# A change to a kernel

A Trainium2 kernel in raw Bass. Each change is traced through the code before it is run; then its result is given, and at the end why.

## The inputs

From the reference program:

~~~python
D_MODEL = 1024
BATCH = 1
SEQ = 256
DEPTH = 2
DEC_BATCH = 8
DEC_SEQ = 8
PAST_LEN = 2048
PAGE_SIZE = 128
A_HEADS = 8
A_HEAD_DIM = 64
A_WIDTH = A_HEADS * A_HEAD_DIM
DECAY_LORA = 64
AAA_LORA = 64
GATE_LORA = 128
A_PROJ = 3 * A_WIDTH + DECAY_LORA + AAA_LORA + GATE_LORA
B_BLOCKS = 8
B_WIDTH = 512
B_BLOCK = B_WIDTH // B_BLOCKS
CONV_W = 4
LRU_C = 8.0
C_HEADS = 4
C_KDIM = 128
C_VDIM = 128
C_KWIDTH = C_HEADS * C_KDIM
C_WIDTH = C_HEADS * C_VDIM
CHUNK = 64
N_IN = A_PROJ + 2 * B_WIDTH + 2 * C_KWIDTH + 2 * C_WIDTH + 3 * D_MODEL
D_FF = 2816
RMS_EPS = 1e-6
GN_EPS = 64e-5
kernel_name = 'hybrid_rwkv7_rglru_hgrn2_decode_step'
~~~

The reference program's inputs, by name, type and shape:

~~~text
x_prompt: float32 [1, 256, 1024]
x_sample: float32 [8, 8, 1024]
state_rwkv: float32 [2, 8, 8, 64, 64]
state_shift: float32 [2, 8, 1792]
state_lru: float32 [2, 8, 512]
state_conv: float32 [2, 8, 3, 512]
state_hgrn: float32 [2, 8, 4, 128, 128]
ffn1_pre_g: float32 [2, 1024]
ffn1_post_g: float32 [2, 1024]
ffn1_wg: float32 [2, 1024, 2816]
ffn1_wu: float32 [2, 1024, 2816]
ffn1_wd: float32 [2, 2816, 1024]
mix_pre_g: float32 [2, 1024]
mix_post_g: float32 [2, 1024]
w_in: float32 [2, 1024, 7936]
rwkv_mu: float32 [2, 1792]
rwkv_w0: float32 [2, 512]
rwkv_w2: float32 [2, 64, 512]
rwkv_a0: float32 [2, 512]
rwkv_a2: float32 [2, 64, 512]
rwkv_g2: float32 [2, 128, 512]
rwkv_k_k: float32 [2, 512]
rwkv_k_a: float32 [2, 512]
rwkv_r_k: float32 [2, 8, 64]
rwkv_ln_g: float32 [2, 512]
rwkv_ln_b: float32 [2, 512]
lru_conv_w: float32 [2, 4, 512]
lru_conv_b: float32 [2, 512]
lru_wa: float32 [2, 8, 64, 64]
lru_ba: float32 [2, 512]
lru_wx: float32 [2, 8, 64, 64]
lru_bx: float32 [2, 512]
lru_lam: float32 [2, 512]
hgrn_lb_logits: float32 [2, 512]
hgrn_norm_g: float32 [2, 512]
proj_a: float32 [2, 512, 1024]
proj_b: float32 [2, 512, 1024]
proj_c: float32 [2, 512, 1024]
w_out: float32 [2, 1024, 1024]
ffn2_pre_g: float32 [2, 1024]
ffn2_post_g: float32 [2, 1024]
ffn2_wg: float32 [2, 1024, 2816]
ffn2_wu: float32 [2, 1024, 2816]
ffn2_wd: float32 [2, 2816, 1024]
~~~

## The kernel

This version passes the check below. Parts that the changes do not touch are left out, as marked.

~~~python
from contextlib import ExitStack
import numpy as np
import concourse.bass as bass
from concourse import mybir
F32 = mybir.dt.float32
U32 = mybir.dt.uint32
ALU = mybir.AluOpType
ACT = mybir.ActivationFunctionType
AX = mybir.AxisListType
P = 128
D = 1024
KD = D // P
L = 2
TP = 256
NB = 8
TS = 8
T = TP + NB * TS
DFF = 2816
KF = DFF // P
CH = 64
NCH = T // CH
HP = 4
BLK = 2048
EPS = 1e-6
GN_EPS = 64e-5
EM05 = float(np.exp(-0.5))
B_F1, B_A, B_B, B_C, B_G0, B_G1, B_PROJ, B_OUT, B_F2, NBLK = 0, 34, 42, 46, 54, 58, 66, 72, 76, 110
Q_F1, Q_A, Q_B, Q_C, Q_G0, Q_G1, Q_PROJ, Q_OUT, Q_F2, NPAIR = 0, 26, 34, 38, 46, 50, 58, 70, 74, 100
PARAMS = [("ffn1_pre_g", 8), ("ffn1_post_g", 8), ("mix_pre_g", 8), ("mix_post_g", 8), ("ffn2_pre_g", 8),
          ("ffn2_post_g", 8), ("rwkv_mu", 14), ("rwkv_w0", 4), ("rwkv_a0", 4), ("rwkv_k_k", 4), ("rwkv_k_a", 4),
          ("rwkv_r_k", 4), ("rwkv_ln_g", 4), ("rwkv_ln_b", 4), ("lru_conv_w", 16), ("lru_conv_b", 4),
          ("lru_ba", 4), ("lru_bx", 4), ("lru_lam", 4), ("hgrn_norm_g", 4)]
PCOL = {}
# ... lines 34 to 37 left out
NPARAM = _n
# ... lines 39 to 64 left out
CONST_AT = constants()[1]
NCONST = sum(w for _, w in CONST_AT.values())
def trunk(nc, xT, wstream, smallw, params, logits, consts, st_shift, st_rwkv, st_lru, st_conv, st_hgrn,
          yT, o_shift, o_rwkv, o_lru, o_conv, o_hgrn):
    ctx = ExitStack()
    with ctx:
        def sb(name, *shape):
            return ctx.enter_context(nc.sbuf_tensor(name, [P, *shape], F32))
        def sem(name):
            return ctx.enter_context(nc.semaphore(name))
        cst = sb("cst", NCONST)
        def const(name, *shape):
            a, w = CONST_AT[name]
            v = cst[:, a:a + w]
            return v.rearrange("p (a b) -> p a b", a=shape[0]) if shape else v
        ident, ones, blk, istack = const("ident"), const("ones"), const("blk"), const("istack")
        mask_p, mask_s, level = const("mask_p"), const("mask_s"), const("level", 7)
        mask_b, seg_a, seg_b = const("mask_b"), const("seg_a"), const("seg_b")
        x = sb("x", KD, T)
        u = sb("u", KD, T)
        ho = sb("ho", KD, T)
        sq = sb("sq", KD, T)
        rt = sb("rt", T)
        rs = sb("rs", T)
        raw = [sb(f"raw{i}", BLK) for i in range(2)]
        sw = sb("sw", 4, 512)
        prm = sb("prm", NPARAM)
        lg = sb("lg", L, 4)
# ... lines 93 to 95 left out
        E = sb("E", 5, NCH, P)
        YE = sb("YE", NCH, P)
        epst = sb("epst", 2)
        pair = sb("pair", 6, T)
        zs = sb("zs", NCH, P)
        btok = sb("btok", NCH, P)
        ktok = sb("ktok", NCH, P)
        vtok = sb("vtok", NCH, CH)
        st = sb("st", NCH, CH)
        stg = sb("stg", CH)
        pn = sb("pn", CH)
# ... lines 107 to 116 left out
        conv_in = sb("conv_in", 4, NB, 3)
        conv_out = sb("conv_out", 4, NB + 1, 3)
        spc = sb("spc", 6, 4)
        ov = sb("ov", 64, T)
        hff, gs = ov[:, 0:KF, :], ov[:, KF:KF + 2, :]
        gate, pbc, oa, lo = ov[:, 0:24, :], ov[:, 24:48, :], ov[:, 48:52, :], ov[:, 52:64, :]
        ob, oc = pbc[:, 0:4, :], pbc[:, 8:12, :]
        pa = gate[:, 0:14, :]
# ... lines 125 to 129 left out
        def chunks(v):
            return v.rearrange("p (c s) -> p c s", c=NCH)
# ... lines 132 to 134 left out
        def streams(v):
            return v.rearrange("p (b v) -> p b v", b=NB)
# ... lines 137 to 148 left out
        XPW = 3 + TP + NB * (3 + TS)
        xp = pair[:, :, :].rearrange("p a t -> p (a t)")[:, 0:4 * XPW].rearrange("p (k n) -> p k n", k=4)
        xc, lr, li, la = sq[:, 0:4, :], sq[:, 4:8, :], ho[:, 0:4, :], ho[:, 4:8, :]
        lth, lb_, lge = lo[:, 0:4, :], lo[:, 4:8, :], lo[:, 8:12, :]
        merged = sq
        dps = ctx.enter_context(nc.psum_tensor("dps", [P, 4, 512], F32))
        mx = ctx.enter_context(nc.psum_tensor("mx", [P, 4, 512], F32))
        mx01 = mx[:, 0:2, :].rearrange("p b n -> p (b n)")
        mx23 = mx[:, 2:4, :].rearrange("p b n -> p (b n)")
        names = """const_loaded x_loaded prm_loaded shift_loaded lru_loaded ss_loaded hs_loaded
        block_done proj_half x_new sq_ready sum_done rt_ready u_ready silu_ready h_ready
        lgexp_in lgexp_out zero_ready eps_ready pa_ready pbc_ready lora_in_ready lora_act_ready lora_done lora_ready
        kk0_ready kksq_ready kn_done norm_ready rkr_ready rk_done cum_ready cumm_ready gam_ready xs_ready ve_ready
        e_ready abq_done abq_ready tok_done tok_ready ao_ready z_done z_ready pt_done t_ready
# ... lines 163 to 170 left out
        S = {n: sem(n) for n in names}
        w_loaded = [sem("w_loaded0"), sem("w_loaded1")]
        pair_free = [sem("pair_free0"), sem("pair_free1")]
        def pcol(name, i, n=1):
            a = PCOL[name]
            return prm[:, a + i:a + i + n] if isinstance(i, int) else prm[:, bass.ds(i + a, n)]
        def tiles_at(t, i, n):
            return t[:, i:i + n, :] if isinstance(i, int) else t[:, bass.ds(i, n), :]
        def tile_at(t, i):
            return t[:, i, :] if isinstance(i, int) else t[:, bass.ds(i, 1), :].rearrange("p a t -> p (a t)")
        def wait_block(eng, l, j):
            eng.wait_ge(S["block_done"], l * NBLK + (j + 3))
        def wait_apart(eng, name, value):
            value = eng.to_reg(value)
            eng.wait_ge(S["const_loaded"], 32)
            eng.wait_ge(S[name], value)
        block = ctx.enter_context(nc.Block())
        @block.sync
        def _(sp):
            sp.dma_start(x[:, :, :], xT).then_inc(S["x_loaded"], 16)
            with sp.Fori(0, L * NBLK // 2) as i:
                for s in range(2):
                    sp.wait_ge(S["block_done"], i * 2 + (s + 1))
                    sp.dma_start(raw[s][:, :], wstream[bass.ds(i * 2 + s, 1), :, :]
                                 .rearrange("a p n -> (a p) n")).then_inc(w_loaded[s], 16)
            sp.wait_ge(S["x_new"], 3 * L + 1)
            sp.dma_start(yT, x[:, :, :]).then_inc(S["y_stored"], 16)
            sp.wait_ge(S["y_stored"], 16)
        @block.gpsimd
        def _(pool):
            pool.dma_start(cst[:, :], consts).then_inc(S["const_loaded"], 16)
            pool.dma_start(lg[:, :, :], logits).then_inc(S["const_loaded"], 16)
            for free in ("shift_free", "lru_free", "ss_free", "hs_free"):
                pool.sem_inc(S[free], 1)
            pool.memset(E[:, :, :, :], 0.0).then_inc(S["zero_ready"], 1)
            pool.memset(YE[:, :, :], 0.0).then_inc(S["zero_ready"], 1)
            def lay(t, l):
                return t[bass.ds(l, 1)]
            with pool.Fori(0, L) as l:
                wait_apart(pool, "x_new", l * 3 + 1)
                pool.dma_start(prm[:, :], lay(params, l).rearrange("a p n -> (a p) n")).then_inc(S["prm_loaded"], 16)
                pool.dma_start(sw[:, :, :], lay(smallw, l).rearrange("a p k n -> (a p) k n"))\
                    .then_inc(S["prm_loaded"], 16)
                pool.dma_start(shift_in[:, :, :], lay(st_shift, l).rearrange("a p k n -> (a p) k n"))\
                    .then_inc(S["shift_loaded"], 16)
                pool.dma_start(lru_in[:, :, :], lay(st_lru, l).rearrange("a p k n -> (a p) k n"))\
                    .then_inc(S["lru_loaded"], 16)
                pool.dma_start(conv_in[:, :, :, :].rearrange("p k b n -> p k (b n)"),
                               lay(st_conv, l).rearrange("a p k n -> (a p) k n")).then_inc(S["lru_loaded"], 16)
                wait_apart(pool, "shift_out_ready", l + 1)
                pool.dma_start(lay(o_shift, l).rearrange("a p k n -> (a p) k n"), shift_out[:, :, :])\
                    .then_inc(S["shift_stored"], 16)
                pool.wait_ge(S["shift_stored"], l * 16 + 16)
                pool.sem_inc(S["shift_free"], 1)
                with pool.Fori(0, HP) as p:
                    n = l * HP + p
                    wait_apart(pool, "oa_ready", n + 1)
                    pool.dma_start(ss[:, :, :], st_rwkv[bass.ds(n, 1)].rearrange("a p b v -> (a p) b v"))\
                        .then_inc(S["ss_loaded"], 16)
                    wait_apart(pool, "ssn_ready", n + 1)
                    pool.dma_start(o_rwkv[bass.ds(n, 1), :, 0:1, :].rearrange("a p b v -> (a p) (b v)"), st[:, 4, :])\
                        .then_inc(S["ss_stored"], 16)
                    pool.dma_start(o_rwkv[bass.ds(n, 1), :, 1:NB + 1, :].rearrange("a p b v -> (a p) b v"),
                                   ssn[:, :, :]).then_inc(S["ss_stored"], 16)
                    pool.wait_ge(S["ss_stored"], n * 32 + 32)
                    pool.sem_inc(S["ss_free"], 1)
                wait_apart(pool, "lru_out_ready", l + 1)
                pool.dma_start(lay(o_lru, l).rearrange("a p k n -> (a p) k n"), lru_out[:, :, :])\
                    .then_inc(S["lru_stored"], 16)
                pool.dma_start(lay(o_conv, l).rearrange("a p k n -> (a p) k n"),
                               conv_out[:, :, :, :].rearrange("p k b n -> p k (b n)")).then_inc(S["lru_stored"], 16)
                pool.wait_ge(S["lru_stored"], l * 32 + 32)
                pool.sem_inc(S["lru_free"], 1)
                with pool.Fori(0, 4) as p:
                    n = l * 4 + p
                    wait_apart(pool, "oc_ready", n + 1)
                    pool.dma_start(hs[:, :, :], st_hgrn[bass.ds(n, 1)].rearrange("a p b v -> (a p) b v"))\
                        .then_inc(S["hs_loaded"], 16)
                    wait_apart(pool, "hsn_ready", n + 1)
                    pool.dma_start(o_hgrn[bass.ds(n, 1), :, 0:1, :].rearrange("a p b v -> (a p) (b v)"), hst[:, 1, :])\
                        .then_inc(S["hs_stored"], 16)
                    pool.dma_start(o_hgrn[bass.ds(n, 1), :, 1:NB + 1, :].rearrange("a p b v -> (a p) b v"),
                                   hsn[:, :, :]).then_inc(S["hs_stored"], 16)
                    pool.wait_ge(S["hs_stored"], n * 32 + 32)
                    pool.sem_inc(S["hs_free"], 1)
            pool.wait_ge(S["shift_stored"], 16 * L)
            pool.wait_ge(S["lru_stored"], 32 * L)
            pool.wait_ge(S["ss_stored"], 32 * HP * L)
            pool.wait_ge(S["hs_stored"], 32 * 4 * L)
        @block.tensor
        def _(pe):
            pe.sem_inc(S["block_done"], 2)
            pe.wait_ge(S["const_loaded"], 32)
            pe.wait_ge(S["zero_ready"], 2)
            def block_in(l, half, s):
                pe.wait_ge(w_loaded[s], (l * (NBLK // 2) + half) * 16 + 16)
            def pair_wait(l, qhalf, s):
                pe.wait_ge(pair_free[s], l * (NPAIR // 2) + qhalf + 1)
            def tiles(s, kt, width, src, half, first=True, last=True, cols=(0, 1), k0=0, col0=0):
                w = raw[s][:, 0:kt * width].rearrange("p (k n) -> p k n", k=kt)
                for c in cols:
                    for k in range(kt):
                        m = pe.matmul(dps[:, 2 * half + c, 0:T], w[:, k, (col0 + c) * P:(col0 + c + 1) * P],
                                      src[:, k0 + k, :], start=first and k == 0, stop=last and k == kt - 1,
                                      skip_group_check=True)
                return m
            def norm_sum(l, idx):
                pe.wait_ge(S["sq_ready"], l * 6 + (idx + 1))
                for k in range(KD):
                    m = pe.matmul(mx[:, 3, 0:T], ones, sq[:, k, :], start=k == 0, stop=k == KD - 1)
                m.then_inc(S["sum_done"], 1)
            def dense(l, b, q, turns):
                with pe.Fori(0, turns) as i:
                    for s in range(2):
                        block_in(l, i + b // 2, s)
                        pair_wait(l, i + q // 2, s)
                        tiles(s, KD, 256, u, s).then_inc(S["block_done"], 1)
            def ffn(l, b, q, f):
                norm_sum(l, 4 * f)
                wait_apart(pe, "u_ready", l * 3 + (2 * f + 1))
                dense(l, b, q, KF // 2)
                wait_apart(pe, "h_ready", l * 22 + (11 * f + 12))
                b1, q1 = b + KF, q + KF
                with pe.Fori(0, 2) as i:
                    for j in range(6):
                        s, half, part = j % 2, j // 3, j % 3
                        block_in(l, i * 3 + (b1 // 2 + j // 2), s)
                        if part == 0:
                            pair_wait(l, i + q1 // 2, half)
                        tiles(s, 8 if part < 2 else 6, 256, hff, half, first=part == 0, last=part == 2,
                              k0=8 * part).then_inc(S["block_done"], 1)
                norm_sum(l, 4 * f + 1)
            def rwkv_pair(l, p):
                n = l * HP + p
                def filler(f):
                    s, c = f // 2, f % 2
                    if c == 0:
                        block_in(l, p + B_C // 2, s)
                        pair_wait(l, p + Q_C // 2, s)
                    m = tiles(s, KD, 256, u, s, cols=(c,))
                    if c == 1:
                        m.then_inc(S["block_done"], 1)
                pe.wait_ge(S["kksq_ready"], n + 1)
                pe.matmul(mx[:, 3, 0:T], blk, kksq, start=True, stop=True).then_inc(S["kn_done"], 1)
# ... lines 315 to 408 left out
            def hgrn_head(l, p):
                n = l * 4 + p
                SPAN = [(0, P), (P, 2 * P), (2 * P, T)]
                def filler(f):
                    s, c = f // 2, f % 2
                    if c == 0:
                        block_in(l, p + B_G1 // 2, s)
                        pair_wait(l, p + Q_G1 // 2, s)
                    m = tiles(s, KD, 256, u, s, cols=(c,))
                    if c == 1:
                        m.then_inc(S["block_done"], 1)
# ... lines 420 to 457 left out
                pe.wait_ge(S["osq_ready"], n + 1)
                pe.matmul(mx[:, 2, 0:T], ones, osq, start=True, stop=True).then_inc(S["om_done"], 1)
            with pe.Fori(0, L) as l:
                pe.wait_ge(S["prm_loaded"], l * 32 + 32)
                ffn(l, B_F1, Q_F1, 0)
                norm_sum(l, 2)
                wait_apart(pe, "u_ready", l * 3 + 2)
                dense(l, B_A, Q_A, 3)
                for s in range(2):
                    block_in(l, B_A // 2 + 3, s)
                    pair_wait(l, Q_A // 2 + 3, s)
                    tiles(s, KD, P, u, s, cols=(0,)).then_inc(S["block_done"], 1)
                dense(l, B_B, Q_B, 1)
                pe.wait_ge(S["lora_act_ready"], l + 1)
# ... lines 472 to 495 left out
                for br, src in enumerate((oa, ob, oc)):
                    for s in range(2):
                        block_in(l, B_PROJ // 2 + br, s)
                        for half in range(2):
                            pair_wait(l, (Q_PROJ + 4 * br + 2 * s) // 2, half)
                            m = tiles(s, 4, 512, src, half, col0=2 * half)
                            m.then_inc(S["block_done"] if half else S["proj_half"], 1)
                wait_apart(pe, "merged_ready", l + 1)
                with pe.Fori(0, 2) as i:
                    for s in range(2):
                        block_in(l, i + B_OUT // 2, s)
                        pair_wait(l, i + Q_OUT // 2, s)
                        tiles(s, KD, 256, merged, s).then_inc(S["block_done"], 1)
                norm_sum(l, 3)
                ffn(l, B_F2, Q_F2, 1)
        @block.scalar
        def _(act):
            def fn(out, in_, f, **kw):
                return nc.scalar.activation(out, in_, f, **kw)
            act.wait_ge(S["const_loaded"], 32)
            act.wait_ge(S["zero_ready"], 2)
            act.wait_ge(S["eps_ready"], 2)
            act.wait_ge(S["x_loaded"], 16)
            act.wait_ge(S["lgexp_in"], 1)
            fn(lgt[:, 2:4, :], lgt[:, 0:2, :], ACT.Exp).then_inc(S["lgexp_out"], 1)
            def norm(l, idx, src):
                if idx % 2 == 0:
                    act.wait_ge(S["x_new"], l * 3 + (idx // 2 + 1))
                else:
                    act.drain()
                fn(sq[:, :, :], src[:, :, :], ACT.Square).then_inc(S["sq_ready"], 1)
                act.wait_ge(S["sum_done"], l * 6 + (idx + 1))
                fn(rt[:, :], mx[:, 3, 0:T], ACT.Sqrt, scale=1.0 / D, bias=epst[:, 0:1]).then_inc(S["rt_ready"], 1)
            def read_pair(l, j, s, dst, f, n=2):
                wait_block(act, l, j)
                return fn(dst, dps[:, 2 * s:2 * s + n, 0:T], f)
            def ffn(l, b, f):
                norm(l, 4 * f, x)
                with act.Fori(0, KF // 2) as i:
                    act.wait_ge(S["h_ready"], l * 22 + i + (11 * f + 1))
                    read_pair(l, i * 2 + b, 0, gs[:, :, :], ACT.Silu).then_inc(pair_free[0], 1)
                with act.Fori(0, 2) as i:
                    for h in range(2):
                        read_pair(l, i * 6 + (b + KF + 3 * h + 2), h, tiles_at(ho, i * 4 + 2 * h, 2), ACT.Copy)\
                            .then_inc(pair_free[h], 1)
                norm(l, 4 * f + 1, ho)
            def rwkv_pair(l, p):
                n = l * HP + p
                act.wait_ge(S["kk0_ready"], n + 1)
                fn(kksq, kk0, ACT.Square).then_inc(S["kksq_ready"], 1)
                act.wait_ge(S["cumm_ready"], n + 1)
                fn(gam, cum, ACT.Exp)
                fn(igam, cum, ACT.Exp, scale=-1.0)
                fn(gamm, cumm, ACT.Exp).then_inc(S["gam_ready"], 1)
                for h in range(2):
                    r = slice(CH * h, CH * h + CH)
                    m = fn(E[r, 4, :, r], chunks(xs[r, 2, :]), ACT.Copy)
                m.then_inc(S["ve_ready"], 1)
                act.wait_ge(S["kn_done"], n + 1)
                fn(nrm, mx[:, 3, 0:T], ACT.Sqrt).then_inc(S["norm_ready"], 1)
                act.wait_ge(S["tok_done"], n * 3 + 1)
                fn(btok[:, :, :], chunks(mx23[:, 0:640]), ACT.Copy).then_inc(S["tok_ready"], 1)
                read_pair(l, p * 2 + B_C, 0, tiles_at(pbc, p * 4 + 8, 2), ACT.Copy).then_inc(pair_free[0], 1)
                act.wait_ge(S["tok_done"], n * 3 + 2)
                fn(ktok[:, :, :], chunks(mx01[:, 0:640]), ACT.Copy).then_inc(S["tok_ready"], 1)
                act.wait_ge(S["tok_done"], n * 3 + 3)
                fn(vtok[:, :, :], chunks(mx[:, 2, 0:T]), ACT.Copy).then_inc(S["tok_ready"], 1)
                for li in range(1, 6):
                    nch = NCH if li <= 2 else NCH - 1
                    act.wait_ge(S["z_done"], n * 6 + (li + 1))
                    fn(zs[:, 0:nch, :], mx01[:, 0:nch * P].rearrange("p (c s) -> p c s", c=nch), ACT.Copy)\
                        .then_inc(S["z_ready"], 1)
                    if li == 4:
                        read_pair(l, p * 2 + (B_C + 1), 1, tiles_at(pbc, p * 4 + 10, 2), ACT.Copy)\
                            .then_inc(pair_free[1], 1)
                act.wait_ge(S["yt_done"], n + 1)
                fn(logd, mx[:, 1, 0:T], ACT.Copy).then_inc(S["yt_ready"], 1)
                act.wait_ge(S["dev_ready"], n + 1)
                fn(cumm, cum, ACT.Square).then_inc(S["devsq_ready"], 1)
                act.wait_ge(S["var_done"], n + 1)
                fn(kk0, mx[:, 3, 0:T], ACT.Sqrt, scale=1.0 / CH, bias=epst[:, 1:2]).then_inc(S["sd_ready"], 1)
            def hgrn_head(l, p):
                n = l * 4 + p
                act.wait_ge(S["oc_ready"], n + 1)
                for dst, t in ((sgq, 8), (sgf, 12), (sgz, 20)):
                    fn(dst, tile_at(pbc, p + t), ACT.Sigmoid)
                fn(hv, tile_at(pbc, p + 16), ACT.Copy).then_inc(S["hsig_ready"], 1)
                act.wait_ge(S["ht_done"], n * 2 + 1)
                fn(vt3[:, 0:2, :], mx[:, 2, 0:2 * P].rearrange("p (c v) -> p c v", c=2), ACT.Copy)
                fn(vt3[0:CH, 2, :], mx[0:CH, 2, 2 * P:3 * P], ACT.Copy).then_inc(S["ht_ready"], 1)
                read_pair(l, p * 2 + B_G1, 0, tiles_at(gate, p * 4 + 8, 2), ACT.Sigmoid).then_inc(pair_free[0], 1)
                read_pair(l, p * 2 + (B_G1 + 1), 1, tiles_at(gate, p * 4 + 10, 2), ACT.Sigmoid)\
                    .then_inc(pair_free[1], 1)
                act.wait_ge(S["ht_done"], n * 2 + 2)
                fn(kt3[:, 0:2, :], mx[:, 3, 0:2 * P].rearrange("p (c v) -> p c v", c=2), ACT.Copy)
                fn(kt3[0:CH, 2, :], mx[0:CH, 3, 2 * P:3 * P], ACT.Copy).then_inc(S["ht_ready"], 1)
                act.wait_ge(S["o_done"], n + 1)
                fn(osb, mx[:, 3, 0:T], ACT.Copy)
                fn(osq, mx[:, 3, 0:T], ACT.Square).then_inc(S["osq_ready"], 1)
                act.wait_ge(S["om_done"], n + 1)
                fn(hrt, mx[:, 2, 0:T], ACT.Sqrt, scale=1.0 / P, bias=epst[:, 0:1]).then_inc(S["osd_ready"], 1)
            with act.Fori(0, L) as l:
                act.wait_ge(S["prm_loaded"], l * 32 + 32)
                ffn(l, B_F1, 0)
                norm(l, 2, x)
                with act.Fori(0, 3) as i:
                    for s in range(2):
                        read_pair(l, i * 2 + (B_A + s), s, tiles_at(pa, i * 4 + 2 * s, 2), ACT.Copy)\
                            .then_inc(pair_free[s], 1)
                for s in range(2):
                    read_pair(l, B_A + 6 + s, s, pa[:, 12 + s:13 + s, :], ACT.Copy, n=1).then_inc(pair_free[s], 1)
                act.drain().then_inc(S["pa_ready"], 1)
                act.wait_ge(S["lora_in_ready"], l + 1)
                fn(bb[0:CH, :], xs[0:CH, 0, :], ACT.Tanh)
                fn(bb[CH:P, :], xs[CH:P, 0, :], ACT.Copy)
                fn(kp, xs[:, 1, :], ACT.Sigmoid).then_inc(S["lora_act_ready"], 1)
                for s in range(2):
                    read_pair(l, B_B + s, s, pbc[:, 2 * s:2 * s + 2, :], ACT.Copy).then_inc(pair_free[s], 1)
                for kind in range(3):
                    act.wait_ge(S["lora_done"], l * 3 + (kind + 1))
# ... lines 616 to 653 left out
                act.wait_ge(S["ob_ready"], l + 1)
                with act.Fori(0, 4) as p:
                    hgrn_head(l, p)
                with act.Fori(0, 2) as i:
                    for s in range(2):
                        read_pair(l, i * 2 + (B_OUT + s), s, tiles_at(ho, i * 4 + 2 * s, 2), ACT.Copy)\
                            .then_inc(pair_free[s], 1)
                norm(l, 3, ho)
                ffn(l, B_F2, 1)
        @block.vector
        def _(dve):
            def tt(out, a, b, op):
                return nc.vector.tensor_tensor(out, a, b, op)
            def mul(out, a, b):
                return nc.vector.tensor_tensor(out, a, b, ALU.mult)
            def stt(out, in0, scalar, in1, op0, op1):
                return nc.vector.scalar_tensor_tensor(out=out, in0=in0, scalar=scalar, in1=in1, op0=op0, op1=op1)
            def ts(out, in0, s1, op0, s2=None, op1=None):
                if op1 is None:
                    return nc.vector.tensor_scalar(out, in0, s1, None, op0)
                return nc.vector.tensor_scalar(out, in0, s1, s2, op0, op1)
            fence = dve.drain
            dve.sem_inc(S["x_new"], 1)
            dve.sem_inc(S["h_ready"], 1)
            dve.sem_inc(S["oa_ready"], 1)
            dve.sem_inc(S["oc_ready"], 1)
            dve.sem_inc(pair_free[0], 1)
            dve.sem_inc(pair_free[1], 1)
            nc.vector.memset(epst[:, 0:1], EPS).then_inc(S["eps_ready"], 1)
            nc.vector.memset(epst[:, 1:2], GN_EPS).then_inc(S["eps_ready"], 1)
            dve.wait_ge(S["const_loaded"], 32)
            tt(lgt[:, 2, :], lg[:, 0, :], lg[:, 1, :], ALU.max)
            fence()
            for i in range(L):
# ... lines 688 to 694 left out
            fence()
            mul(lbt[:, 1, :], lgt[:, 3, :], lgt[:, 1, :])
            dve.wait_ge(S["x_loaded"], 16)
            dve.wait_ge(S["zero_ready"], 2)
            fence()
            def norm_in(l, idx, gname):
                dve.wait_ge(S["rt_ready"], l * 6 + (idx + 1))
                nc.vector.reciprocal(rs[:, :], rt[:, :])
                fence()
                for k in range(KD):
                    m = stt(u[:, k, :], x[:, k, :], pcol(gname, k), rs[:, :], ALU.mult, ALU.mult)
                m.then_inc(S["u_ready"], 1)
            def norm_out(l, idx, gname, step):
                dve.wait_ge(S["rt_ready"], l * 6 + (idx + 1))
                nc.vector.reciprocal(rs[:, :], rt[:, :])
                fence()
                for k in range(KD):
                    stt(ho[:, k, :], ho[:, k, :], pcol(gname, k), rs[:, :], ALU.mult, ALU.mult)
                fence()
                stt(x[:, :, :], ho[:, :, :], step, x[:, :, :], ALU.mult, ALU.add).then_inc(S["x_new"], 1)
            def ffn(l, b, f):
                names = (("ffn1_pre_g", "ffn1_post_g"), ("ffn2_pre_g", "ffn2_post_g"))[f]
                norm_in(l, 4 * f, names[0])
                q = (Q_F1, Q_F2)[f]
                with dve.Fori(0, KF // 2) as i:
                    dve.wait_ge(pair_free[0], l * (NPAIR // 2) + i + (q // 2 + 2))
                    wait_block(dve, l, i * 2 + (b + 1))
                    mul(tiles_at(hff, i * 2, 2), dps[:, 2:4, 0:T], gs[:, :, :]).then_inc(pair_free[1], 1)
                    dve.drain().then_inc(S["h_ready"], 1)
                norm_out(l, 4 * f + 1, names[1], 0.5)
            def token_shift(l, src, k0, nk, strided):
                mu0 = PCOL["rwkv_mu"]
                if strided is None:
# ... lines 728 to 874 left out
            def rglru(l):
# ... lines 876 to 906 left out
                ts(spc[:, 4, :], spc[:, 3, :], -8.0, ALU.mult)
                ts(spc[:, 5, :], spc[:, 3, :], 8.0, ALU.mult).then_inc(S["lam_ready"], 1)
                mul(li, li, xc)
                dve.wait_ge(S["a_ready"], l + 1)
                mul(lb_, la, la)
                fence()
                stt(lb_, lb_, 1.0, lth, ALU.add, ALU.mult).then_inc(S["b2_ready"], 1)
                starts = TP, T, TS
                las, lbs = (v[:, :, TP:T].rearrange("p k (b n) -> p k b n", b=NB)[:, :, :, 0] for v in (la, lb_))
                h0 = lru_out[:, :, 1:NB + 1]
                mul(h0, las, lru_in[:, :, :])
# ... lines 918 to 957 left out
                    def part(v, which):
                        return v[:, 0:e].rearrange("p (n w) -> p n w", w=2 * h)[:, :, which * h:which * h + h]
                    def edge(v, which):
                        last = v[:, 0:e].rearrange("p (n w) -> p n w", w=2 * h)[:, :, which * h + h - 1:which * h + h]
                        return last.to_broadcast([P, e // (2 * h), h])
# ... lines 963 to 1035 left out
def tiles_first(a, n):
    a = a.reshape(a.shape[0], n, P, *a.shape[2:])
    return np.moveaxis(a, 2, 1)
# ... lines 1039 to 1043 left out
        for kt in k_parts:
# ... lines 1045 to 1050 left out
def kernel(**inputs):
    import concourse.bacc as _bacc
    from concourse.bass_utils import run_bass_kernel_spmd as _run
    I = {k: np.asarray(v) for k, v in inputs.items()}
# ... lines 1055 to 1094 left out
    args = {k: nc.dram_tensor(f"in_{k}", v.shape, F32, kind="ExternalInput").ap() for k, v in arrays.items()}
    args.update({k: nc.dram_tensor(f"out_{k}", s, F32, kind="ExternalOutput").ap() for k, s in outs.items()})
# ... lines 1097 to 1111 left out
~~~

## The check

Each version is built for the chip and then run in the instruction-level simulator with its race detector on. The run must end, and the outputs must be finite and agree with the reference within bounds. A version can fail by a data race, a semaphore race, a deadlock, NaN or inf, wrong values, a read of memory that it has not written, or a refusal by the build. The simulator fills memory that was never written with NaN and refuses most reads of bytes that still belong to an earlier tile.

## Change 1, to the kernel above

~~~diff
--- before.py
+++ after.py
@@ -3,6 +3,7 @@
 import concourse.bass as bass
 from concourse import mybir
 F32 = mybir.dt.float32
+F32R = mybir.dt.float32r
 U32 = mybir.dt.uint32
 ALU = mybir.AluOpType
 ACT = mybir.ActivationFunctionType
@@ -25,6 +26,7 @@
 GN_EPS = 64e-5
 EM05 = float(np.exp(-0.5))
 B_F1, B_A, B_B, B_C, B_G0, B_G1, B_PROJ, B_OUT, B_F2, NBLK = 0, 34, 42, 46, 54, 58, 66, 72, 76, 110
+NFF = 2 * (B_A - B_F1)
 Q_F1, Q_A, Q_B, Q_C, Q_G0, Q_G1, Q_PROJ, Q_OUT, Q_F2, NPAIR = 0, 26, 34, 38, 46, 50, 58, 70, 74, 100
 PARAMS = [("ffn1_pre_g", 8), ("ffn1_post_g", 8), ("mix_pre_g", 8), ("mix_post_g", 8), ("ffn2_pre_g", 8),
           ("ffn2_post_g", 8), ("rwkv_mu", 14), ("rwkv_w0", 4), ("rwkv_a0", 4), ("rwkv_k_k", 4), ("rwkv_k_a", 4),
@@ -70,6 +72,10 @@
     with ctx:
         def sb(name, *shape):
             return ctx.enter_context(nc.sbuf_tensor(name, [P, *shape], F32))
+        def shared(name, *shape, views=()):
+            with ExitStack() as before:
+                split = [before.enter_context(nc.sbuf_tensor(n, [P, *s], F32R)) for n, s in views]
+            return sb(name, *shape), *split
         def sem(name):
             return ctx.enter_context(nc.semaphore(name))
         cst = sb("cst", NCONST)
@@ -82,8 +88,8 @@
         mask_b, seg_a, seg_b = const("mask_b"), const("seg_a"), const("seg_b")
         x = sb("x", KD, T)
         u = sb("u", KD, T)
-        ho = sb("ho", KD, T)
-        sq = sb("sq", KD, T)
+        ho, uh = shared("ho", KD, T, views=[("uh", (KD, T))])
+        sq, ul = shared("sq", KD, T, views=[("ul", (KD, T))])
         rt = sb("rt", T)
         rs = sb("rs", T)
         raw = [sb(f"raw{i}", BLK) for i in range(2)]
@@ -96,11 +102,10 @@
         E = sb("E", 5, NCH, P)
         YE = sb("YE", NCH, P)
         epst = sb("epst", 2)
-        pair = sb("pair", 6, T)
-        zs = sb("zs", NCH, P)
-        btok = sb("btok", NCH, P)
-        ktok = sb("ktok", NCH, P)
-        vtok = sb("vtok", NCH, CH)
+        tmp, *wlo = shared("tmp", 13 * T, views=[("wlo0", (BLK,)), ("wlo1", (BLK,))])
+        pair = tmp[:, 0:6 * T].rearrange("p (a t) -> p a t", a=6)
+        zs, btok, ktok = (tmp[:, i * T:(i + 2) * T].rearrange("p (c s) -> p c s", c=NCH) for i in (6, 8, 10))
+        vtok = tmp[:, 12 * T:13 * T].rearrange("p (c s) -> p c s", c=NCH)
         st = sb("st", NCH, CH)
         stg = sb("stg", CH)
         pn = sb("pn", CH)
@@ -117,8 +122,8 @@
         conv_in = sb("conv_in", 4, NB, 3)
         conv_out = sb("conv_out", 4, NB + 1, 3)
         spc = sb("spc", 6, 4)
-        ov = sb("ov", 64, T)
-        hff, gs = ov[:, 0:KF, :], ov[:, KF:KF + 2, :]
+        ov, hfh, hfl, *whi = shared("ov", 64, T, views=[("hfh", (KF, T)), ("hfl", (KF, T)), ("whi0", (BLK,)), ("whi1", (BLK,))])
+        gs, h32 = ov[:, 60:62, :], ov[:, 62:64, :]
         gate, pbc, oa, lo = ov[:, 0:24, :], ov[:, 24:48, :], ov[:, 48:52, :], ov[:, 52:64, :]
         ob, oc = pbc[:, 0:4, :], pbc[:, 8:12, :]
         pa = gate[:, 0:14, :]
@@ -155,8 +160,8 @@
         mx = ctx.enter_context(nc.psum_tensor("mx", [P, 4, 512], F32))
         mx01 = mx[:, 0:2, :].rearrange("p b n -> p (b n)")
         mx23 = mx[:, 2:4, :].rearrange("p b n -> p (b n)")
-        names = """const_loaded x_loaded prm_loaded shift_loaded lru_loaded ss_loaded hs_loaded
-        block_done proj_half x_new sq_ready sum_done rt_ready u_ready silu_ready h_ready
+        names = """const_loaded lg_loaded x_loaded prm_loaded shift_loaded lru_loaded ss_loaded hs_loaded
+        block_done proj_half x_new sq_ready hi_ready lo_ready uf_ready uh_ready sum_done rt_ready u_ready silu_ready h_ready
         lgexp_in lgexp_out zero_ready eps_ready pa_ready pbc_ready lora_in_ready lora_act_ready lora_done lora_ready
         kk0_ready kksq_ready kn_done norm_ready rkr_ready rk_done cum_ready cumm_ready gam_ready xs_ready ve_ready
         e_ready abq_done abq_ready tok_done tok_ready ao_ready z_done z_ready pt_done t_ready
@@ -182,32 +187,41 @@
             eng.wait_ge(S["block_done"], l * NBLK + (j + 3))
         def wait_apart(eng, name, value):
             value = eng.to_reg(value)
-            eng.wait_ge(S["const_loaded"], 32)
+            eng.wait_ge(S["const_loaded"], 16)
             eng.wait_ge(S[name], value)
         block = ctx.enter_context(nc.Block())
         @block.sync
         def _(sp):
             sp.dma_start(x[:, :, :], xT).then_inc(S["x_loaded"], 16)
-            with sp.Fori(0, L * NBLK // 2) as i:
-                for s in range(2):
-                    sp.wait_ge(S["block_done"], i * 2 + (s + 1))
-                    sp.dma_start(raw[s][:, :], wstream[bass.ds(i * 2 + s, 1), :, :]
-                                 .rearrange("a p n -> (a p) n")).then_inc(w_loaded[s], 16)
-            sp.wait_ge(S["x_new"], 3 * L + 1)
+            sp.dma_start(cst[:, :], consts).then_inc(S["const_loaded"], 16)
+            def load(l, i, b, s):
+                sp.dma_start(raw[s][:, :], wstream[bass.ds(l * NBLK + i * 2 + (b + s), 1), :, :]
+                             .rearrange("a p n -> (a p) n")).then_inc(w_loaded[s], 16)
+            with sp.Fori(0, L) as l:
+                with sp.Fori(0, B_A // 2 + 1) as i:
+                    for s in range(2):
+                        sp.wait_ge(S["lo_ready"], l * NFF + i * 2 + (s + 1))
+                        load(l, i, 0, s)
+                with sp.Fori(0, (B_F2 - B_A) // 2) as i:
+                    for s in range(2):
+                        sp.wait_ge(S["block_done"], l * NBLK + i * 2 + (B_A + 2 + s + 1))
+                        load(l, i, B_A + 2, s)
+                with sp.Fori(0, B_A // 2 - 1) as i:
+                    for s in range(2):
+                        sp.wait_ge(S["lo_ready"], l * NFF + i * 2 + (B_A + 2 + s + 1))
+                        load(l, i, B_F2 + 2, s)
+            sp.wait_ge(S["x_new"], (3 * L + 1) * 4)
             sp.dma_start(yT, x[:, :, :]).then_inc(S["y_stored"], 16)
             sp.wait_ge(S["y_stored"], 16)
         @block.gpsimd
         def _(pool):
-            pool.dma_start(cst[:, :], consts).then_inc(S["const_loaded"], 16)
-            pool.dma_start(lg[:, :, :], logits).then_inc(S["const_loaded"], 16)
+            pool.dma_start(lg[:, :, :], logits).then_inc(S["lg_loaded"], 16)
             for free in ("shift_free", "lru_free", "ss_free", "hs_free"):
                 pool.sem_inc(S[free], 1)
-            pool.memset(E[:, :, :, :], 0.0).then_inc(S["zero_ready"], 1)
-            pool.memset(YE[:, :, :], 0.0).then_inc(S["zero_ready"], 1)
             def lay(t, l):
                 return t[bass.ds(l, 1)]
             with pool.Fori(0, L) as l:
-                wait_apart(pool, "x_new", l * 3 + 1)
+                wait_apart(pool, "x_new", l * 12 + 4)
                 pool.dma_start(prm[:, :], lay(params, l).rearrange("a p n -> (a p) n")).then_inc(S["prm_loaded"], 16)
                 pool.dma_start(sw[:, :, :], lay(smallw, l).rearrange("a p k n -> (a p) k n"))\
                     .then_inc(S["prm_loaded"], 16)
@@ -260,46 +274,69 @@
         @block.tensor
         def _(pe):
             pe.sem_inc(S["block_done"], 2)
-            pe.wait_ge(S["const_loaded"], 32)
-            pe.wait_ge(S["zero_ready"], 2)
+            pe.wait_ge(S["const_loaded"], 16)
             def block_in(l, half, s):
                 pe.wait_ge(w_loaded[s], (l * (NBLK // 2) + half) * 16 + 16)
             def pair_wait(l, qhalf, s):
                 pe.wait_ge(pair_free[s], l * (NPAIR // 2) + qhalf + 1)
-            def tiles(s, kt, width, src, half, first=True, last=True, cols=(0, 1), k0=0, col0=0):
+            def tiles(s, kt, width, src, half, cols=(0, 1), col0=0, fresh=None):
                 w = raw[s][:, 0:kt * width].rearrange("p (k n) -> p k n", k=kt)
                 for c in cols:
                     for k in range(kt):
+                        if fresh and c == 0 and k % 2 == 0:
+                            u_wait(*fresh, k)
                         m = pe.matmul(dps[:, 2 * half + c, 0:T], w[:, k, (col0 + c) * P:(col0 + c + 1) * P],
-                                      src[:, k0 + k, :], start=first and k == 0, stop=last and k == kt - 1,
+                                      src[:, k, :], start=k == 0, stop=k == kt - 1, skip_group_check=True)
+                return m
+            def norm_sum(l, idx, turns=range(4)):
+                for j in turns:
+                    pe.wait_ge(S["sq_ready"], l * 24 + (4 * idx + j + 1))
+                    for k in (2 * j, 2 * j + 1):
+                        m = pe.matmul(mx[:, 3, 0:T], ones, sq[:, k, :], start=k == 0, stop=k == KD - 1,
                                       skip_group_check=True)
-                return m
-            def norm_sum(l, idx):
-                pe.wait_ge(S["sq_ready"], l * 6 + (idx + 1))
-                for k in range(KD):
-                    m = pe.matmul(mx[:, 3, 0:T], ones, sq[:, k, :], start=k == 0, stop=k == KD - 1)
-                m.then_inc(S["sum_done"], 1)
-            def dense(l, b, q, turns):
+                    if j == 3:
+                        m.then_inc(S["sum_done"], 1)
+            def u_wait(l, n, k):
+                pe.wait_ge(S["u_ready"], l * 12 + (4 * n + k // 2 + 1))
+            def dense(l, b, q, turns, n_in=None):
                 with pe.Fori(0, turns) as i:
                     for s in range(2):
                         block_in(l, i + b // 2, s)
                         pair_wait(l, i + q // 2, s)
-                        tiles(s, KD, 256, u, s).then_inc(S["block_done"], 1)
+                        tiles(s, KD, 256, u, s, fresh=None if n_in is None or s else (l, n_in))\
+                            .then_inc(S["block_done"], 1)
+            def split_tiles(s, kt, hi, lo_, half, first=True, last=True, k0=0, fresh=None):
+                wh, wl = (v[s][:, 0:kt * 256].rearrange("p (k n) -> p k n", k=kt) for v in (whi, wlo))
+                for c in range(2):
+                    for k in range(kt):
+                        if fresh and c == 0 and k % 2 == 0:
+                            u_wait(*fresh, k)
+                        for i, (w, v) in enumerate(((wh, hi), (wh, lo_), (wl, hi))):
+                            m = pe.matmul(dps[:, 2 * half + c, 0:T], w[:, k, c * P:(c + 1) * P], v[:, k0 + k, :],
+                                          start=first and k == 0 and i == 0, stop=last and k == kt - 1 and i == 2,
+                                          skip_group_check=True)
+                return m
             def ffn(l, b, q, f):
+                def split_in(i, j):
+                    pe.wait_ge(S["lo_ready"], l * NFF + i * 2 + (B_A * f + j + 3))
                 norm_sum(l, 4 * f)
-                wait_apart(pe, "u_ready", l * 3 + (2 * f + 1))
-                dense(l, b, q, KF // 2)
-                wait_apart(pe, "h_ready", l * 22 + (11 * f + 12))
-                b1, q1 = b + KF, q + KF
-                with pe.Fori(0, 2) as i:
-                    for j in range(6):
-                        s, half, part = j % 2, j // 3, j % 3
-                        block_in(l, i * 3 + (b1 // 2 + j // 2), s)
-                        if part == 0:
-                            pair_wait(l, i + q1 // 2, half)
-                        tiles(s, 8 if part < 2 else 6, 256, hff, half, first=part == 0, last=part == 2,
-                              k0=8 * part).then_inc(S["block_done"], 1)
-                norm_sum(l, 4 * f + 1)
+                with pe.Fori(0, KF // 2) as i:
+                    for s in range(2):
+                        split_in(i, s)
+                        pair_wait(l, i + q // 2, s)
+                        split_tiles(s, KD, uh[:, :, :], ul[:, :, :], s, fresh=None if s else (l, 2 * f))\
+                            .then_inc(S["block_done"], 1)
+                for j in range(12):
+                    half, part = j // 3, j % 3
+                    pe.wait_ge(S["lo_ready"], l * NFF + (B_A * f + KF + j + 3))
+                    if part == 0:
+                        pair_wait(l, (q + KF + half) // 2, half % 2)
+                    pe.wait_ge(S["h_ready"], l * 22 + (11 * f + 1 + (4, 8, 11)[part]))
+                    split_tiles(j % 2, 8 if part < 2 else 6, hfh, hfl, half % 2, first=part == 0, last=part == 2,
+                                k0=8 * part).then_inc(S["block_done"], 1)
+                    if j in (4, 7, 10):
+                        norm_sum(l, 4 * f + 1, (j // 3 - 1,))
+                norm_sum(l, 4 * f + 1, (3,))
             def rwkv_pair(l, p):
                 n = l * HP + p
                 def filler(f):
@@ -461,8 +498,7 @@
                 pe.wait_ge(S["prm_loaded"], l * 32 + 32)
                 ffn(l, B_F1, Q_F1, 0)
                 norm_sum(l, 2)
-                wait_apart(pe, "u_ready", l * 3 + 2)
-                dense(l, B_A, Q_A, 3)
+                dense(l, B_A, Q_A, 3, n_in=1)
                 for s in range(2):
                     block_in(l, B_A // 2 + 3, s)
                     pair_wait(l, Q_A // 2 + 3, s)
@@ -501,44 +537,63 @@
                             m = tiles(s, 4, 512, src, half, col0=2 * half)
                             m.then_inc(S["block_done"] if half else S["proj_half"], 1)
                 wait_apart(pe, "merged_ready", l + 1)
-                with pe.Fori(0, 2) as i:
-                    for s in range(2):
-                        block_in(l, i + B_OUT // 2, s)
-                        pair_wait(l, i + Q_OUT // 2, s)
-                        tiles(s, KD, 256, merged, s).then_inc(S["block_done"], 1)
-                norm_sum(l, 3)
+                for j in range(4):
+                    block_in(l, (B_OUT + j) // 2, j % 2)
+                    pair_wait(l, (Q_OUT + j) // 2, j % 2)
+                    tiles(j % 2, KD, 256, merged, j % 2).then_inc(S["block_done"], 1)
+                    if j:
+                        norm_sum(l, 3, (j - 1,))
+                norm_sum(l, 3, (3,))
                 ffn(l, B_F2, Q_F2, 1)
         @block.scalar
         def _(act):
             def fn(out, in_, f, **kw):
                 return nc.scalar.activation(out, in_, f, **kw)
-            act.wait_ge(S["const_loaded"], 32)
+            act.wait_ge(S["const_loaded"], 16)
             act.wait_ge(S["zero_ready"], 2)
             act.wait_ge(S["eps_ready"], 2)
             act.wait_ge(S["x_loaded"], 16)
             act.wait_ge(S["lgexp_in"], 1)
             fn(lgt[:, 2:4, :], lgt[:, 0:2, :], ACT.Exp).then_inc(S["lgexp_out"], 1)
-            def norm(l, idx, src):
-                if idx % 2 == 0:
-                    act.wait_ge(S["x_new"], l * 3 + (idx // 2 + 1))
-                else:
-                    act.drain()
-                fn(sq[:, :, :], src[:, :, :], ACT.Square).then_inc(S["sq_ready"], 1)
+            def root(l, idx):
                 act.wait_ge(S["sum_done"], l * 6 + (idx + 1))
                 fn(rt[:, :], mx[:, 3, 0:T], ACT.Sqrt, scale=1.0 / D, bias=epst[:, 0:1]).then_inc(S["rt_ready"], 1)
+            def norm(l, idx):
+                for j in range(4):
+                    act.wait_ge(S["x_new"], l * 12 + (4 * (idx // 2) + j + 1))
+                    fn(sq[:, 2 * j:2 * j + 2, :], x[:, 2 * j:2 * j + 2, :], ACT.Square).then_inc(S["sq_ready"], 1)
+                root(l, idx)
+            def read_squared(l, j, s, k):
+                wait_block(act, l, j)
+                src = dps[:, 2 * s:2 * s + 2, 0:T]
+                fn(sq[:, k:k + 2, :], src, ACT.Square).then_inc(S["sq_ready"], 1)
+                fn(ho[:, k:k + 2, :], src, ACT.Copy).then_inc(pair_free[s], 1)
+            def split_hi(l, i, j, s, f):
+                act.wait_ge(w_loaded[s], (l * (NBLK // 2) + i + ((0, B_F2)[f] + j) // 2) * 16 + 16)
+                wait_block(act, l, i * 2 + ((0, B_F2)[f] + j - 2))
+                fn(whi[s][:, :], raw[s][:, :], ACT.Copy).then_inc(S["hi_ready"], 1)
             def read_pair(l, j, s, dst, f, n=2):
                 wait_block(act, l, j)
                 return fn(dst, dps[:, 2 * s:2 * s + n, 0:T], f)
             def ffn(l, b, f):
-                norm(l, 4 * f, x)
+                for s in range(2):
+                    split_hi(l, 0, s, s, f)
+                norm(l, 4 * f)
+                for j in range(4):
+                    act.wait_ge(S["uf_ready"], l * 8 + (4 * f + j + 1))
+                    fn(uh[:, 2 * j:2 * j + 2, :], u[:, 2 * j:2 * j + 2, :], ACT.Copy)\
+                        .then_inc(S["uh_ready"], 1)
                 with act.Fori(0, KF // 2) as i:
                     act.wait_ge(S["h_ready"], l * 22 + i + (11 * f + 1))
                     read_pair(l, i * 2 + b, 0, gs[:, :, :], ACT.Silu).then_inc(pair_free[0], 1)
-                with act.Fori(0, 2) as i:
-                    for h in range(2):
-                        read_pair(l, i * 6 + (b + KF + 3 * h + 2), h, tiles_at(ho, i * 4 + 2 * h, 2), ACT.Copy)\
-                            .then_inc(pair_free[h], 1)
-                norm(l, 4 * f + 1, ho)
+                    for s in range(2):
+                        split_hi(l, i, 2 + s, s, f)
+                for j in range(12):
+                    if j % 3 == 2:
+                        read_squared(l, b + KF + j, j // 3 % 2, j // 3 * 2)
+                    if j < 10:
+                        split_hi(l, 0, KF + j + 2, j % 2, f)
+                root(l, 4 * f + 1)
             def rwkv_pair(l, p):
                 n = l * HP + p
                 act.wait_ge(S["kk0_ready"], n + 1)
@@ -597,7 +652,7 @@
             with act.Fori(0, L) as l:
                 act.wait_ge(S["prm_loaded"], l * 32 + 32)
                 ffn(l, B_F1, 0)
-                norm(l, 2, x)
+                norm(l, 2)
                 with act.Fori(0, 3) as i:
                     for s in range(2):
                         read_pair(l, i * 2 + (B_A + s), s, tiles_at(pa, i * 4 + 2 * s, 2), ACT.Copy)\
@@ -654,11 +709,9 @@
                 act.wait_ge(S["ob_ready"], l + 1)
                 with act.Fori(0, 4) as p:
                     hgrn_head(l, p)
-                with act.Fori(0, 2) as i:
-                    for s in range(2):
-                        read_pair(l, i * 2 + (B_OUT + s), s, tiles_at(ho, i * 4 + 2 * s, 2), ACT.Copy)\
-                            .then_inc(pair_free[s], 1)
-                norm(l, 3, ho)
+                for j in range(4):
+                    read_squared(l, B_OUT + j, j % 2, 2 * j)
+                root(l, 3)
                 ffn(l, B_F2, 1)
         @block.vector
         def _(dve):
@@ -673,7 +726,8 @@
                     return nc.vector.tensor_scalar(out, in0, s1, None, op0)
                 return nc.vector.tensor_scalar(out, in0, s1, s2, op0, op1)
             fence = dve.drain
-            dve.sem_inc(S["x_new"], 1)
+            dve.sem_inc(S["x_new"], 4)
+            dve.sem_inc(S["lo_ready"], 2)
             dve.sem_inc(S["h_ready"], 1)
             dve.sem_inc(S["oa_ready"], 1)
             dve.sem_inc(S["oc_ready"], 1)
@@ -681,7 +735,10 @@
             dve.sem_inc(pair_free[1], 1)
             nc.vector.memset(epst[:, 0:1], EPS).then_inc(S["eps_ready"], 1)
             nc.vector.memset(epst[:, 1:2], GN_EPS).then_inc(S["eps_ready"], 1)
-            dve.wait_ge(S["const_loaded"], 32)
+            nc.vector.memset(E[:, :, :, :], 0.0).then_inc(S["zero_ready"], 1)
+            nc.vector.memset(YE[:, :, :], 0.0).then_inc(S["zero_ready"], 1)
+            dve.wait_ge(S["const_loaded"], 16)
+            dve.wait_ge(S["lg_loaded"], 16)
             tt(lgt[:, 2, :], lg[:, 0, :], lg[:, 1, :], ALU.max)
             fence()
             for i in range(L):
@@ -695,32 +752,55 @@
             fence()
             mul(lbt[:, 1, :], lgt[:, 3, :], lgt[:, 1, :])
             dve.wait_ge(S["x_loaded"], 16)
-            dve.wait_ge(S["zero_ready"], 2)
             fence()
-            def norm_in(l, idx, gname):
+            def norm_in(l, idx, gname, split=False):
                 dve.wait_ge(S["rt_ready"], l * 6 + (idx + 1))
                 nc.vector.reciprocal(rs[:, :], rt[:, :])
                 fence()
-                for k in range(KD):
-                    m = stt(u[:, k, :], x[:, k, :], pcol(gname, k), rs[:, :], ALU.mult, ALU.mult)
-                m.then_inc(S["u_ready"], 1)
+                def low(j):
+                    k = slice(2 * j, 2 * j + 2)
+                    dve.wait_ge(S["uh_ready"], l * 8 + (idx + j + 1))
+                    tt(ul[:, k, :], u[:, k, :], uh[:, k, :].bitcast(F32), ALU.subtract).then_inc(S["u_ready"], 1)
+                for j in range(4):
+                    for k in (2 * j, 2 * j + 1):
+                        m = stt(u[:, k, :], x[:, k, :], pcol(gname, k), rs[:, :], ALU.mult, ALU.mult)
+                    m.then_inc(S["uf_ready" if split else "u_ready"], 1)
+                    if split and j:
+                        low(j - 1)
+                if split:
+                    low(3)
             def norm_out(l, idx, gname, step):
                 dve.wait_ge(S["rt_ready"], l * 6 + (idx + 1))
                 nc.vector.reciprocal(rs[:, :], rt[:, :])
                 fence()
-                for k in range(KD):
-                    stt(ho[:, k, :], ho[:, k, :], pcol(gname, k), rs[:, :], ALU.mult, ALU.mult)
-                fence()
-                stt(x[:, :, :], ho[:, :, :], step, x[:, :, :], ALU.mult, ALU.add).then_inc(S["x_new"], 1)
+                for j in range(4):
+                    for k in (2 * j, 2 * j + 1):
+                        stt(ho[:, k, :], ho[:, k, :], pcol(gname, k), rs[:, :], ALU.mult, ALU.mult)
+                    fence()
+                    k = slice(2 * j, 2 * j + 2)
+                    stt(x[:, k, :], ho[:, k, :], step, x[:, k, :], ALU.mult, ALU.add).then_inc(S["x_new"], 1)
             def ffn(l, b, f):
                 names = (("ffn1_pre_g", "ffn1_post_g"), ("ffn2_pre_g", "ffn2_post_g"))[f]
-                norm_in(l, 4 * f, names[0])
                 q = (Q_F1, Q_F2)[f]
+                def split_lo(i, j, s):
+                    dve.wait_ge(S["hi_ready"], l * NFF + i * 2 + (B_A * f + j + 1))
+                    tt(wlo[s][:, :], raw[s][:, :], whi[s][:, :].bitcast(F32), ALU.subtract).then_inc(S["lo_ready"], 1)
+                for s in range(2):
+                    split_lo(0, s, s)
+                norm_in(l, 4 * f, names[0], split=True)
                 with dve.Fori(0, KF // 2) as i:
+                    split_lo(i, 2, 0)
                     dve.wait_ge(pair_free[0], l * (NPAIR // 2) + i + (q // 2 + 2))
                     wait_block(dve, l, i * 2 + (b + 1))
-                    mul(tiles_at(hff, i * 2, 2), dps[:, 2:4, 0:T], gs[:, :, :]).then_inc(pair_free[1], 1)
+                    mul(h32, dps[:, 2:4, 0:T], gs[:, :, :]).then_inc(pair_free[1], 1)
+                    fence()
+                    nc.vector.tensor_copy(tiles_at(hfh, i * 2, 2), h32)
+                    fence()
+                    tt(tiles_at(hfl, i * 2, 2), h32, tiles_at(hfh, i * 2, 2).bitcast(F32), ALU.subtract)
                     dve.drain().then_inc(S["h_ready"], 1)
+                    split_lo(i, 3, 1)
+                for j in range(2, 12):
+                    split_lo(0, KF + j, j % 2)
                 norm_out(l, 4 * f + 1, names[1], 0.5)
             def token_shift(l, src, k0, nk, strided):
                 mu0 = PCOL["rwkv_mu"]
@@ -911,7 +991,6 @@
                 mul(lb_, la, la)
                 fence()
                 stt(lb_, lb_, 1.0, lth, ALU.add, ALU.mult).then_inc(S["b2_ready"], 1)
-                starts = TP, T, TS
                 las, lbs = (v[:, :, TP:T].rearrange("p k (b n) -> p k b n", b=NB)[:, :, :, 0] for v in (la, lb_))
                 h0 = lru_out[:, :, 1:NB + 1]
                 mul(h0, las, lru_in[:, :, :])
~~~

### Trace

1. Inventory, in diff order.
 - F32R and `NFF = 2 * (B_A - B_F1)` = 68 appear.
 - `shared` frees the F32R views and then allocates the F32 tensor in their space: uh under ho, ul under sq, wlo0/1 under tmp, and hfh, hfl, whi0/1 under ov. pair, zs, btok, ktok and vtok become slices of tmp; gs moves to rows 60:62, and h32 takes 62:64.
 - New semaphores are lg_loaded, hi_ready, lo_ready, uf_ready and uh_ready. const_loaded now means 16.
 - SP gets three load loops per layer. The E and YE memsets move to the vector engine.
 - PE: `norm_sum` goes in four turns, u is waited for in pairs of rows, and the FFN uses `split_tiles` with three products. B_OUT is unrolled with norm sums interleaved.
 - ACT gains `root`, `read_squared` and `split_hi`, and its `norm` is rewritten. The vector engine gains `split_lo` and `low`, with x_new at four per norm_out.

2. Sizes, in floats per partition. With T = 320, ov holds 64*320 = 20480. hfh and hfl take 14080, and two whi blocks end at 18176, below gs at 60*320 = 19200. tmp holds 4160 against 4096 for the two wlo blocks. ho/uh and sq/ul are equal in size. The views fit, assuming allocation from the released base.

3. Can SP overwrite raw too early? lo_ready starts at 2, so FF split n finished means at least n+3. Block 0 waits for 1, block 2 for 3 (split 0), and block 35 for 36 (split 33). Middle block 36 waits `block_done` at 37, meaning block 34 done; block 77 waits for block 75. In the last loop block 78 waits lo_ready for 37, which is FF split 34 (block 76), and block 109 waits for 68, split 65. Layer 1 block 0 waits for 69, split 66. The counts agree; split_lo follows hi_ready, so ACT has read raw as well.

4. Could the FFN pipeline hang? At i = 0 the vector engine's `split_lo(i, 2, 0)` needs hi for block 2. ACT gives it after the SiLU of block 0, with w_loaded for block 2, which SP issues after lo of block 0. PE computes block 1 from the earlier splits, so the later multiply is reached. Trip i = 10 splits blocks 22 and 23, and the j loops then cover 24 to 33. PE's block j waits for lo_ready at KF+j+3, the matching count. `h_ready` waits 5, 9 and 12 for f = 0 match an initial 1 plus 4, 8 and 11 increments. At j = 2 ACT reads the finished half before split_hi of block KF+4, while PE at j = 3 uses the other half. No cycle appears.

5. Are the chunked norm counts right? u_ready is 12 per layer: FFN1 takes 1..4, the mixer 5..8 and FFN2 9..12, equal to `l * 12 + (4 * n + k // 2 + 1)` with n = 0, 1, 2. uf_ready and uh_ready are 8 per layer. sq_ready is 24 and x_new 12 per layer plus the initial 4. The s = 1 tiles skip the wait, but s = 0 has waited through k = 6 on the same PE queue. These close.

6. Does ul under sq, or uh under ho, collide in the FFN? ul is written after `rt_ready`, which follows sum_done, so PE has read the squares. The second phase's `read_squared` overwrites sq and ho after block KF+2; PE's matmuls complete in program order per the Trainium skill (TensorE page), so every phase-one read of uh and ul is over. This closes for the FFN, whose second-phase moving operands are hfh and hfl in ov.

7. Is the same `read_squared` safe at B_OUT? There the moving operand is `merged`, and the unchanged line says `merged = sq`. PE runs `tiles(j % 2, KD, 256, merged, j % 2)` for j = 0..3, and every one reads rows 0..7 of sq.

8. Trip j = 0: PE reads sq[:, 0:8], writes dps banks 0 and 1, and block_done reaches l*110+72+3. ACT's `read_squared(l, B_OUT + j, j % 2, 2 * j)` waits for exactly that value, then executes `fn(sq[:, k:k + 2, :], src, ACT.Square)` with k = 0, over sq[:, 0:2].
 Trip j = 1 on PE needs only `block_in` for raw[1] and `pair_wait` on pair_free[1]. Neither depends on ACT's square of j = 0, and `if j:` skips a norm sum after j = 0. PE therefore reads sq[:, 0] and sq[:, 1] for block 73 while ACT may write them.
 ACT in turn waits for block 72, not block 73. Nothing orders this pair in either direction.

9. Could an earlier wait close it? The pair_free[1] value for Q_OUT+1 was met by the previous reader of that half, in the projection phase, before this square. merged_ready precedes both accesses. `block_in` tracks a weight load whose SP wait is block 71 done, which again precedes the square. The replaced code wrote the evacuated rows to ho and squared into sq only after waiting for the last B_OUT block; that delay went away with the hunk.

10. The following trips add wrong values. After j = 1, PE's `norm_sum(l, 3, (0,))` waits for the first square, then j = 2 multiplies rows 0:2 of sq that certainly hold squares instead of merged values. Rows 2:4 are unordered against j = 2 as well. Row 0:2 corruption would show as wrong outputs even without a detector, but it comes after the unordered access at j = 1.

11. Remaining places, briefly. whi covers the end of pbc, all of oa and part of lo; FFN2's first split_hi follows root(l, 3) on ACT, after PE has finished projection and B_OUT. `norm_sum` accumulates in mx bank 3 while other matmuls use dps banks, so its has_written bits are not cleared between turns. F32R operands are written by Copy, tensor_copy or subtract under F32R names, and read back through `.bitcast(F32)`. E and YE zeroing is signalled by zero_ready for ACT, and PE meets E only later. Bodies of rwkv_pair, rglru, hgrn_head and halves are partly left out; nothing is guessed there.

12. Forecast: the first fault is the B_OUT overlap in layer 0, with ACT squaring into sq[:, 0:2] and PE reading merged there for the next block, unordered. The wrong values at j = 2 are certain too but come later; a race detector should report the overlap first.

Verdict before the run: it fails with a data race (chance of passing: 3 in 100).

### Result

The version failed with a data race.

~~~text
RaceCondition: Single-core race (core 0)
WRITE(sq) without proper synchronization with prior op READ(sq) which is PE instruction #2969, but this WRITE is only synchronized with PE instructions through #2960.
Prior Instruction I-2102 :  PE Matmult out=[dt.float32@dps_set+1536:[[2048, 128], [1, 320]]] in=[dt.float32@sq_set:[[2560, 128], [1, 320]], dt.float32@raw1_set+128:[[2048, 128], [1, 128]]] start_tensor_calc=True stop_tensor_calc=False tile_size=(128, 128) tile_position=(0, 0) 
Current Instruction I-3533 : ACT Activation wait:S[block_done]>=R[Activation_tmp_3530] out=[dt.float32@sq_set:[[2560, 128], [1, 640]]] in=[dt.float32@dps_set:[[2048, 128], [512, 2], [1, 320]], 0, 1, 0] func=ActivationFunctionType.Square  update:S[sq_ready]++1
~~~

## Trying a fix

Steps 7 to 9 found it. WRITE(sq) by I-3533 is the j = 0 Square over sq[:, 0:2]; it knows PE only through #2960, likely block 72's last matmul. I-2102, #2969, reads sq row 0 as `merged` with raw1 for block 73 into dps bank 3, unordered with it.

~~~diff
--- before.py
+++ after.py
@@ -542,7 +542,5 @@
                     pair_wait(l, (Q_OUT + j) // 2, j % 2)
                     tiles(j % 2, KD, 256, merged, j % 2).then_inc(S["block_done"], 1)
-                    if j:
-                        norm_sum(l, 3, (j - 1,))
-                norm_sum(l, 3, (3,))
+                norm_sum(l, 3)
                 ffn(l, B_F2, Q_F2, 1)
         @block.scalar
@@ -711,5 +709,8 @@
                     hgrn_head(l, p)
                 for j in range(4):
-                    read_squared(l, B_OUT + j, j % 2, 2 * j)
+                    read_pair(l, B_OUT + j, j % 2, ho[:, 2 * j:2 * j + 2, :], ACT.Copy).then_inc(pair_free[j % 2], 1)
+                act.drain()
+                for j in range(4):
+                    fn(sq[:, 2 * j:2 * j + 2, :], ho[:, 2 * j:2 * j + 2, :], ACT.Square).then_inc(S["sq_ready"], 1)
                 root(l, 3)
                 ffn(l, B_F2, 1)
~~~

The last Copy waits for block 75, so every matmul that reads `merged` is complete before the first Square writes sq. The drain makes ho readable. PE no longer waits for a square between blocks, so the later squares cannot block it; sq_ready still rises by four and each pair_free by two. No space is added. The remaining risk is a hidden fault in FFN2, in layer 1 or in a left-out line, since the run stopped in layer 0. Chance of passing: 84 in 100.

The patched version passed the check.

The pass confirms that Squares begun after block 75's Copy leave `merged` intact and that the run ends with both layers right; the patched version was not run on a chip. It cures the fault, because all four blocks read all eight rows of sq. It gives up the B_OUT overlap: norm sums between blocks and squaring straight from dps. FFN's `read_squared` stays, with hfh and hfl as operands, and needs no mending.

## Why change 1 failed

The rule is from the code and the message: a semaphore wait covers PE work up to the counted increment, not later matmuls. Before the change, ACT evacuated the pairs to ho and squared only after the last block's `block_done`. A chip would be harmed too (not run): the engines are independent per the Trainium skill's architecture page, and the j = 2 matmuls come after `norm_sum(l, 3, (0,))`, so they would read squares.

The trace in hindsight. The forecast was right. Steps 7 and 8 decided it: the alias and the wait for block 72 alone. Recounted: block_done 72+3 per layer, SP's middle and last loops (37, 68), ov's 18176 against 19200, and 4160 against 4096 all hold. So does step 9: block 73's load waits for `block_done` 74, of which 2 are initial, so block 71 is done. The failing run settles the j = 1 overlap; it stopped before the wrong values of j = 2, and the patched version removes both by squaring after the last block. Steps 2 and 11 left view placement and partly omitted bodies open; the pass supports them for the simulator.

To carry over. When a change starts writing a buffer per block instead of after the whole loop, look up every alias of that buffer and check whether later blocks of the loop still read it as an operand.
